# A change to a kernel

A Trainium2 kernel in raw Bass. Each change is traced through the code before it is run; then its result is given, and at the end why.

## The inputs

From the reference program:

~~~python
D_MODEL = 1024
BATCH = 1
SEQ = 512
DEPTH = 2
N_EVEN = (DEPTH + 1) // 2
N_ODD = DEPTH // 2
RMS_EPS = 1e-6
D_FF = 2816
MAX_POS_OFFSET = 1024
GLA_HEADS = 4
GLA_DK = 128
GLA_DV = 256
GLA_QK = GLA_HEADS * GLA_DK
GLA_V = GLA_HEADS * GLA_DV
GLA_GATE_RANK = 16
GLA_GATE_NORMALIZER = 16.0
GLA_CHUNK = 64
SSM_HEADS = 16
SSM_HEADDIM = 64
SSM_DINNER = SSM_HEADS * SSM_HEADDIM
SSM_GROUPS = 4
SSM_DSTATE = 128
SSM_CONV = 4
SSM_CHUNK = 64
SSM_CONV_DIM = SSM_DINNER + 2 * SSM_GROUPS * SSM_DSTATE
AB_SPLITS = (GLA_QK, GLA_QK, GLA_V, GLA_V, GLA_GATE_RANK, SSM_DINNER, SSM_CONV_DIM, SSM_HEADS)
AB_IN = sum(AB_SPLITS)
AB_CAT = GLA_V + SSM_DINNER
MLA_HEADS = 8
MLA_Q_RANK = 384
MLA_KV_RANK = 256
MLA_NOPE = 128
MLA_ROPE = 64
MLA_V = 128
MLA_QK = MLA_NOPE + MLA_ROPE
MLA_DOWN = MLA_Q_RANK + MLA_KV_RANK + MLA_ROPE
ROPE_THETA = 10000.0
ATTN_BLOCK = 128
kernel_name = "hybrid_gla_ssd_mla_macaron"
~~~

The reference program's inputs, by name, type and shape:

~~~text
x: float32 [1, 512, 1024]
positions: int32 [1, 512]
ffn1_pre_norm: float32 [2, 1024]
ffn1_w_gate: float32 [2, 1024, 2816]
ffn1_w_up: float32 [2, 1024, 2816]
ffn1_w_down: float32 [2, 2816, 1024]
ffn1_post_norm: float32 [2, 1024]
mix_pre_norm: float32 [2, 1024]
mix_post_norm: float32 [2, 1024]
ffn2_pre_norm: float32 [2, 1024]
ffn2_w_gate: float32 [2, 1024, 2816]
ffn2_w_up: float32 [2, 1024, 2816]
ffn2_w_down: float32 [2, 2816, 1024]
ffn2_post_norm: float32 [2, 1024]
ab_w_in: float32 [1, 1024, 6176]
gla_w_gate2: float32 [1, 16, 512]
gla_b_gate2: float32 [1, 512]
gla_norm: float32 [1, 256]
ssm_conv_w: float32 [1, 4, 2048]
ssm_conv_b: float32 [1, 2048]
ssm_dt_bias: float32 [1, 16]
ssm_a_log: float32 [1, 16]
ssm_d: float32 [1, 16]
ssm_norm: float32 [1, 1024]
ab_w_out: float32 [1, 2048, 1024]
mla_w_down: float32 [1, 1024, 704]
mla_q_norm: float32 [1, 384]
mla_w_uq: float32 [1, 384, 1536]
mla_kv_norm: float32 [1, 256]
mla_w_ukv: float32 [1, 256, 2048]
mla_w_o: float32 [1, 1024, 1024]
~~~

## The kernel

This version passes the check below. Parts that the changes do not touch are left out, as marked.

~~~python
from contextlib import ExitStack
import numpy as np
import concourse.bass as bass
from concourse import mybir
F32 = mybir.dt.float32
F32R = mybir.dt.float32r
I32 = mybir.dt.int32
U8 = mybir.dt.uint8
ALU = mybir.AluOpType
ACT = mybir.ActivationFunctionType
AX_X = mybir.AxisListType.X
ds = bass.ds
P = 128
T = 512
NC = T // P
# ... lines 16 to 23 left out
GH, GDV = 4, 256
RANK = 16
SPANS = (64, 32, 16, 8, 4, 2, 1)
SH, SV, SG = 16, 64, 4
A_LOW, A_LOW_AGAIN, DT_ROWS = 64, 96, 64
# ... lines 29 to 56 left out
    for name, count in (("even_out", 6), ("odd_out", 4)):
        inner |= set(range(stages[name][0], stages[name][0] + count))
    user, buffer, before = [None] * RING, [], []
# ... lines 60 to 70 left out
    at = {}
# ... lines 72 to 100 left out
def build_trunk(nc, dram, out):
# ... lines 102 to 108 left out
    with ExitStack() as ctx:
        def sb(name, shape, dt=F32):
            return ctx.enter_context(nc.sbuf_tensor(name, shape, dt))
        def sem(name):
            return ctx.enter_context(nc.semaphore(name))
# ... lines 114 to 116 left out
        ident = sb("ident", [P, P])
        ones = sb("ones", [P, P])
# ... lines 119 to 123 left out
        temps, = parts(("temps", 8, T, F32))
# ... lines 125 to 139 left out
        normed, update = parts(("normed", DK, T, F32), ("update", DK, T, F32))
# ... lines 141 to 165 left out
        def rows(region, at, count=1):
# ... lines 167 to 179 left out
        V_ROWS, G_ROWS, Q, K, LOG_A, SMALL = 0, 8, 16, 20, 24, 28
# ... lines 181 to 187 left out
        small, dt_rows, far1, far2, exp_cum = [rows(a_rows, n)[0:DT_ROWS, :] for n in (SMALL, 29, 43, 38, 39)]
        cum_early = rows(a_rows, 42)[0:DT_ROWS, :]
        gate2 = rows(a_rows, 32)
        HALF_P = P // 2
        MASKS = len(SPANS) * HALF_P + P
# ... lines 193 to 195 left out
        ssm_cols = early_rows[:, 0, 272:272 + 14 * SH].rearrange("p (n h) -> p n h", h=SH)
        token_rows = [early_rows[:, 1, c * 256:c * 256 + 256] for c in range(2)] + [late_rows[:, 0, c * 256:c * 256 + 256] for c in range(2)]
        token_pair = late_rows[:, 0, :]
        scores = temps[:, 6, :].rearrange("p (c t) -> p c t", c=NC)
        k_dec = [temps[:, 4 + b, :] for b in range(2)]
        gla_far = [temps[:, 7, 0:3 * P], late_rows[:, 1, 0:2 * P], late_rows[:, 1, 2 * P:3 * P]]
# ... lines 202 to 218 left out
            return 2 * g + m if m < 2 else 4 * m + g
        gain_row = temps[0:1, 6:8, :].rearrange("p a t -> p (a t)")
        x_dt = temps[:, 0:2, :].rearrange("p a (b v) -> p (a b) v", b=2)
# ... lines 222 to 232 stand in the diff
        cos, sin, krope = rows(a_rows, 28), rows(a_rows, 29), rows(a_rows, 30)
        rope_swapped = [rows(update, 3 + i) for i in range(MH // 2)]
        causal, turn_mat = rows(a_rows, 31)[:, 0:P], rows(a_rows, 31)[:, P:2 * P]
        angle = [rows(a_rows, row) for row in (42, 43, 30)]
        latent_squares = [temps[:, row, :] for row in (0, 1, None, 4, 5, 6) if row is not None]
        rstd_rows = temps[:, 7, :]
# ... lines 239 to 241 left out
        PROBS_AT = {3: 0, 2: T, 0: T + 3 * P, 1: 2 * T}
# ... lines 243 to 248 left out
        ssm_chunk_decay = mixer_cols[0:DT_ROWS, 160:164]
        head_sums, group_sums = mixer_cols[:, 164:168], mixer_cols[:, 168:172]
        ps = ctx.enter_context(nc.psum_tensor("ps", [P, 8, T], F32))
# ... lines 252 to 280 left out
        log_a_ready = sem("log_a_ready")
        gla_diff, gla_decay, gla_factors = sem("gla_diff"), sem("gla_decay"), sem("gla_factors")
        gla_products, gla_merged, far_taken = sem("gla_products"), sem("gla_merged"), sem("far_taken")
# ... lines 284 to 289 stand in the diff
        decay_exp, decay_ready = sem("decay_exp"), sem("decay_ready")
        near_done, y_far_done, y_far_taken, y_gated = sem("near_done"), sem("y_far_done"), sem("y_far_taken"), sem("y_gated")
        group_squares, y_scaled, group_turned = sem("group_squares"), sem("y_scaled"), sem("group_turned")
# ... lines 293 to 308 left out
        for kind, _, m, at, _ in odd_tiles:
# ... lines 310 to 315 left out
        FAR = [(0, 1), (1, 2), (2, 3), (0, 2), (1, 3), (0, 3)]
        even_at, tile_end, gates_end = plan_even()
# ... lines 318 to 321 left out
        def _(sp):
# ... lines 323 to 328 left out
            def load_gain_pre(s):
# ... lines 330 to 332 left out
                sp.dma_start(gain_pre[:, :], dram["gains"][s:s + 1, :].to_broadcast([P, D])).then_inc(gain_pre_in, 16)
            def load_gain_post(s):
# ... lines 335 to 338 left out
                sp.dma_start(gain_post[:, :], dram["gains"][N_SUB + s:N_SUB + s + 1, :].to_broadcast([P, D])).then_inc(gain_post_in, 16)
# ... lines 340 to 362 left out
        def _(pool):
            nc.gpsimd.memset(ones[:, :], 1.0).then_inc(consts_made, 1)
# ... lines 365 to 374 left out
            def power(n, to):
                pool.wait_ge(mean_ready, n + 1)
                nc.gpsimd.tensor_tensor(to, mean[:, :], minus_half[:, :], ALU.pow).then_inc(rstd_col_ready, 1)
# ... lines 378 to 401 left out
        def _(act):
            steps = [0]
            def after(ins):
                steps[0] += 1
                ins.then_inc(act_step, 1)
                act.wait_ge(act_step, steps[0])
            def copy(to, source, scale=1.0):
                return nc.scalar.activation(to, source, ACT.Copy, scale=scale)
            def split_high(n):
# ... lines 411 to 413 left out
                copy(w_hi[buffer_of[n]][:, :], raw[n % RAW][:, :]).then_inc(hi_done, 1)
            squares = [0]
            def mean_square(source, to):
# ... lines 417 to 420 left out
                nc.scalar.activation(junk[n % 2][:, :], source, ACT.Square, scale=1.0 / 32.0, accum_out=to).then_inc(square_done, 1)
# ... lines 422 to 439 left out
            def high_of_h(b, c):
                for half in range(2):
                    act.wait_ge(turned, 8 * b + 2 * c + half + 1)
                    copy(chunk(h_hi, c, half), four(ps[:, 2 * (c % 2) + half, :])).then_inc(h_hi_ready, 1)
            def boundary(b):
# ... lines 445 to 474 left out
                if b == ODD:
                    act.dma_start(angle[0].bitcast(I32), dram["positions"].to_broadcast([P, T])).then_inc(odd_in, 16)
# ... lines 477 to 496 left out
            def ffn(f, s):
                first = first_slot[s]
                for tile in range(FT):
# ... lines 500 to 504 left out
                    copy(rows(a_hi, tile), rows(a_rows, FT + tile)).then_inc(a_hi_ready, 1)
                out_stage(s, last_slot[s] + RING)
            def even():
# ... lines 508 to 523 left out
                def take_blocks(place):
                    while upcoming["block"] < 4 and 32 * (upcoming["block"] + 1) <= place:
                        b = upcoming["block"]
                        for c in range(NC):
                            wait_tokens(b, c, stream + 4 * b + 4)
                            if b % 2 == 0:
                                copy(rows(a_rows, V_ROWS + 2 * b + c), ps[:, c, :]).then_inc(vg_taken, 1)
# ... lines 531 to 543 left out
                def conv_to(place):
                    while upcoming["tile"] < 16 and tile_end[upcoming["tile"]] <= place:
                        n = upcoming["tile"]
                        of = conv_column(n)
                        act.wait_ge(slot_done, stream + tile_end[n] // 8)
                        if n >= 8:
                            act.wait_ge(near_done, 4 * (n // 4 - 1))
                        nc.scalar.activation(rows(a_rows, conv_row(n)), ps[:, conv_bank(n), :], ACT.Identity,
                                             bias=conv_b[:, of:of + 1], scale=conv_w[:, of, 3:4]).then_inc(conv_started, 1)
                        upcoming["tile"] += 1
# ... lines 554 to 565 left out
                def clear(place):
                    take_blocks(place)
                    conv_to(place)
                    take_z(place)
# ... lines 570 to 577 left out
                def cat_high(k, gain):
                    copy(cat[:, cat_hi_row[k], :], ps[:, 6 + k % 2, :], gain).then_inc(cat_hi_ready, 1)
# ... lines 580 to 587 left out
                def head(h):
                    log_a = rows(a_rows, h + LOG_A)
                    def decay_of(h, j):
                        act.wait_ge(gla_diff, h * 8 + (j + 1))
                        nc.scalar.activation(scaled[j % 2], scaled[j % 2], ACT.Exp, scale=1.0 / 16.0).then_inc(gla_decay, 1)
# ... lines 593 to 601 left out
                    nc.scalar.activation(scaled[0][:, 0:3 * P], scaled[0][:, 0:3 * P], ACT.Exp, scale=1.0 / 16.0).then_inc(gla_decay, 1)
# ... lines 603 to 608 left out
                    copy(gla_far_rest, ps[:, 7, 0:3 * P]).then_inc(far_taken, 1)
# ... lines 610 to 619 left out
                def group(g):
# ... lines 621 to 627 left out
                    def exponential(r):
                        clear(even_at["decay", g, r])
                        act.wait_ge(diff_taken, 4 * g + r + 1)
                        nc.scalar.activation(decay[g][r], decay[g][r], ACT.Exp).then_inc(decay_exp, 1)
# ... lines 632 to 637 left out
                    keep_up(even_at["x", g] + 4)
                    clear(even_at["x", g] + 7)
                    turn_group(g - 1) if g else turn_head(GH - 1)
                    clear(even_at["decay", g, 0] if g + 1 < SG else even_at["x", g] + 9)
# ... lines 642 to 645 left out
                    conv_to(tile_end[4 * g + 3])
                    silu_bc(g)
                    keep_up(even_at["cb", g])
# ... lines 649 to 659 stand in the diff
                        head_row(g + 1, 0)
                        head_row(g + 1, 1)
                    act.wait_ge(y_gated, g + 1)
# ... lines 663 to 669 left out
                    for c in range(NC):
                        copy(token_rows[c], token_rows[c], rstd_col[:, c:c + 1]).then_inc(y_scaled, 1)
# ... lines 672 to 680 left out
                nc.scalar.activation(far1, far1, ACT.Exp, scale=-1.0)
                nc.scalar.activation(a_log, a_log, ACT.Exp).then_inc(dt_act, 1)
                act.wait_ge(logit_ready, GH)
                after(nc.scalar.activation(temps[:, 0:GH, :], temps[:, 0:GH, :], ACT.Exp, scale=-1.0))
                nc.scalar.activation(a_rows[:, 34:34 + GH, :], temps[:, 0:GH, :], ACT.Ln, bias=1.0).then_inc(softplus_ready, 1)
                act.wait_ge(dt_signal, 2)
                nc.scalar.activation(cum_early, far2, ACT.Ln).then_inc(dt_act, 1)
                take(6)
                split_to(-16)
                take(7)
                split_to(-8)
                take(8)
# ... lines 693 to 699 stand in the diff
                for h in range(1, GH):
                    head(h)
                for g in range(SG):
# ... lines 703 to 705 left out
                out_stage(EVEN, upcoming["slot"], (even_at["group_turn", SG - 1] - 320) // 8)
            def odd():
                first = first_slot[ODD]
                def take_latent(n):
                    act.wait_ge(slot_done, first + n + 1)
                    source = ps[:, first_bank(n), :]
                    if LATENT_BLOCK[n] is None:
                        copy(rows(a_rows, KROPE_RAW), source).then_inc(krope_taken, 1)
# ... lines 714 to 717 left out
                    copy(latent_hi[:, of, :], source, latent_gain[:, of:of + 1]).then_inc(latent_hi_ready, 1)
# ... lines 719 to 724 left out
                def take_q(u):
                    i, m, source = wait_tile(u)
                    copy(rows(a_rows, QROPE + i if m == 0 else QN + 2 * i + m - 1), source).then_inc(q_taken, 1)
                def take_v(u):
                    i, c, source = wait_tile(u)
                    copy(rows(a_rows, VT + 2 * c + i), source, rstd_col[:, c:c + 1]).then_inc(v_taken, 1)
                def swap(i):
                    act.wait_ge(rope_done, i + 2)
                    source = rows(a_rows, QROPE + i)
                    act.dma_start(rope_swapped[i][0:64, :], source[64:128, :]).then_inc(rope_swap, 16)
                    act.dma_start(rope_swapped[i][64:128, :], source[0:64, :]).then_inc(rope_swap, 16)
# ... lines 736 to 743 left out
                def turned_probs(n, start, stop):
                    a, b, c = SCORE_BANKS[n % 2]
                    for part, (at, bank, width) in list(enumerate(((0, a, T), (T, b, T), (2 * T, a, 2 * P))))[start:stop]:
                        act.wait_ge(probs_turned, 3 * n + part + 1)
                        copy(probs_t[:, at:at + width], ps[:, bank, 0:width]).then_inc(turned_act, 1)
                def output_high(n):
                    act.wait_ge(att_done, n + 1)
                    copy(rows(o_hi, n), ps[:, SCORE_BANKS[n % 2][2], :]).then_inc(o_hi_ready, 1)
# ... lines 752 to 796 left out
            act.dma_start(ident[:, :], dram["ident"]).then_inc(consts_in, 16)
# ... lines 798 to 814 left out
        def _(pe):
            def products(bank, n, column, hi, lo, first, last, at=0):
                b = buffer_of[n]
                w_h, w_l = w_hi[b][:, column:column + P], w_lo[b][:, column:column + P]
                to = ps[:, bank, at:at + hi.shape[-1]]
# ... lines 820 to 855 left out
            def first_four(s):
                first = first_slot[s]
                if s == 0:
                    warm(6)
                    pe.wait_ge(gain_row_in, 16)
                    for half in range(2):
                        nc.tensor.matmul(ps[:, 4 + half, :], ones[0:1, :], gain_row[:, half * T:half * T + T], start=True, stop=True).then_inc(gain_spread, 1)
# ... lines 863 to 949 left out
            def even():
# ... lines 951 to 977 left out
                def gates(g):
                    first = stream + gates_end[g] // 8 - 2
                    for n in range(2):
                        slot_ready(first + n)
                        b = buffer_of[first + n]
                        for c in range(NC):
                            if (n, c % 2) == (0, 0):
                                pe.wait_ge(conv_done, 4 * g + c // 2 + 1)
                            to = ps[:, z_bank(g, c // 2), (c % 2) * 256:(c % 2) * 256 + 256]
                            for part in range(4):
# ... lines 988 to 990 left out
                                last = nc.tensor.matmul(to, h_lo[:, block, cols], w_hi[b][:, of], start=False, stop=(block, c % 2) == (DK - 1, 1))
# ... lines 992 to 997 left out
                def projections():
# ... lines 999 to 1016 left out
                    yield from first_half(s, block_source, lambda index: pe.wait_ge(cat_lo_ready, index + 1))
                projecting = projections()
                def project_to(place):
                    while placed[0] < place:
# ... lines 1021 to 1035 stand in the diff
                    pe.wait_ge(head_gated, 4 * h + 4)
                    for m in range(2):
                        for c in range(NC):
                            last = nc.tensor.transpose(ps[:, 6 + m, c * P:c * P + P], token_rows[c][:, m * P:m * P + P], ident[:, :])
                        last.then_inc(head_turned, 1)
                def turn_group(g):
                    pe.wait_ge(y_scaled, 4 * g + 4)
                    for m in range(2):
                        for c in range(NC):
                            last = nc.tensor.transpose(ps[:, 6 + m, c * P:c * P + P], token_rows[c][:, m * P:m * P + P], ident[:, :])
                        last.then_inc(group_turned, 1)
                def head(h):
                    for j in range(len(SPANS)):
                        project_to(even_at["level", h, j])
# ... lines 1050 to 1057 left out
                    if h:
                        project_to(even_at["head_turn", h - 1])
                        turn_head(h - 1)
                    project_to(even_at["own", h])
# ... lines 1062 to 1072 left out
                    if h == 1:
                        pe.wait_ge(cols_ready, 2)
# ... lines 1075 to 1084 left out
                    for ic in range(NC):
                        to = ps[:, 6 + ic // 2, (ic % 2) * GDV:(ic % 2) * GDV + GDV]
# ... lines 1087 to 1094 left out
                def group(g):
                    x_rows = [rows(a_rows, conv_row(4 * g + m)) for m in range(2)]
                    b_row, c_row = [rows(a_rows, conv_row(4 * g + m)) for m in (2, 3)]
                    def decays(first):
# ... lines 1099 to 1103 left out
                        else:
                            pe.wait_ge(diff_taken, n)
# ... lines 1106 to 1111 left out
                    def near(r):
                        project_to(even_at["near", g, r])
                        pe.wait_ge(decay_ready, 4 * g + r + 1)
                        for c in range(NC):
                            to = ps[:, 6 + c // 2, (c % 2) * 256 + r * SV:(c % 2) * 256 + r * SV + SV]
                            last = nc.tensor.matmul(to, decay[g][r][:, c * P:c * P + P], x_dt[:, c, r * SV:r * SV + SV], start=False,
                                                    stop=r == 3 and c % 2 == 1)
                        last.then_inc(near_done, 1)
                    project_to(even_at["x", g])
# ... lines 1121 to 1125 left out
                    for c in range(NC):
                        for m in range(2):
                            last = nc.tensor.transpose(ps[:, 4 + c // 2, (c % 2) * 256 + m * P:(c % 2) * 256 + m * P + P],
                                                       x_rows[m][:, c * P:c * P + P], ident[:, :])
                    last.then_inc(x_turned, 1)
                    project_to(even_at["x", g] + 7)
                    turn_group(g - 1) if g else turn_head(GH - 1)
                    decays(0)
                    project_to(even_at["cb", g])
                    pe.wait_ge(bc_silu, g + 1)
                    pe.wait_ge(cat_lo_ready, 2 * GH + 2 * g)
# ... lines 1137 to 1145 stand in the diff
                    pe.wait_ge(cb_far_taken, g + 1)
                    decays(2)
                    pe.wait_ge(skip_ready, g + 1)
                    for c in range(NC):
                        for m in range(2):
                            at = (c % 2) * 256 + m * P
# ... lines 1152 to 1166 stand in the diff
                pe.wait_ge(even_in, 48)
                pe.wait_ge(small_taken, 1)
                pe.wait_ge(tile_taken, QK0 + 3)
# ... lines 1170 to 1177 left out
                project_to(even_at["group_turn", SG - 1])
# ... lines 1179 to 1182 left out
            def odd():
# ... lines 1184 to 1192 left out
                def norm_sums(n, source, bank, chunks):
                    pe.wait_ge(latent_summed, n + 1)
                    for column, c in enumerate(chunks):
                        last = nc.tensor.matmul(ps[:, bank, column:column + 1], source[:, c * P:c * P + P], ones[:, 0:1], start=True, stop=True)
# ... lines 1197 to 1256 left out
                def turned_block(n, bank, at, kc, queries):
                    for place, qt in enumerate(queries):
                        source = probs[n % 2][:, PROBS_AT[qt] + kc * P:PROBS_AT[qt] + kc * P + P]
# ... lines 1260 to 1285 left out
                nc.tensor.matmul(ps[:, 3, :], ones[:, :], other[1], start=True, stop=True).then_inc(spread_ready, 1)
# ... lines 1287 to 1335 left out
        def _(dve):
# ... lines 1337 to 1342 left out
            def after(ins):
                signal(ins)
                settle()
            def tt(to, a, b, op):
                return nc.vector.tensor_tensor(to, a, b, op)
            def ts(to, a, s1, s2, op0, op1=ALU.bypass):
                return nc.vector.tensor_scalar(to, a, s1, s2, op0, op1) if s2 is not None else nc.vector.tensor_scalar(to, a, s1, None, op0)
# ... lines 1350 to 1360 left out
            def update1(b, c):
                dve.wait_ge(square_done, squares_before(b, "F", c))
                ts(stat(MEANF, b, c), stat(SSF0, b, c), stat(SSF1, b, c), EPS, ALU.add, ALU.add).then_inc(meanf_ready, 1)
                stt(chunk(update, c, 1), four(ps[:, 4 + c, :]), 1.0 if b - 1 in (EVEN, ODD) else 0.5, four(gain_post[:, T:D]),
                    ALU.mult, ALU.mult).then_inc(update1_done, 1)
            def add_update(b, c):
# ... lines 1367 to 1369 left out
                for half in range(2):
                    part = four(x[:, c, half * T:half * T + T])
                    stt(part, chunk(update, c, half), stat(RF, b, c), part, ALU.mult, ALU.add).then_inc(x_ready, 1)
            def mean_x(b, c):
                dve.wait_ge(square_done, squares_before(b, "X", c))
                ts(stat(MEANX, b, c), stat(SSX0, b, c), stat(SSX1, b, c), EPS, ALU.add, ALU.add).then_inc(meanx_ready, 1)
# ... lines 1376 to 1460 left out
            def ffn(f, s):
                first = first_slot[s]
                for tile in range(FT):
                    dve.wait_ge(silu_done, FT * f + tile + 1)
                    dve.wait_ge(slot_done, first + 2 * tile + 2)
                    tt(rows(a_rows, FT + tile), rows(a_rows, tile), ps[:, (5 + 2 * tile) % 8, :], ALU.mult).then_inc(a_ready, 1)
# ... lines 1467 to 1470 left out
                    tt(rows(a_lo, tile), rows(a_rows, FT + tile), rows(a_hi, tile).bitcast(F32), ALU.subtract).then_inc(a_lo_ready, 1)
                out_stage(s, last_slot[s] + RING)
            def even():
# ... lines 1474 to 1479 left out
                def conv_to(place):
                    while upcoming["tile"] < 16 and tile_end[upcoming["tile"]] <= place:
                        n = upcoming["tile"]
                        of, row = conv_column(n), rows(a_rows, conv_row(n))
                        dve.wait_ge(conv_started, n + 1)
                        for back in (1, 2, 3):
                            if back > 1:
                                dve.wait_ge(conv_step, 2 * n + back - 1)
                            stt(row[:, back:T], ps[:, conv_bank(n), 0:T - back], conv_w[:, of, 3 - back:4 - back], row[:, back:T],
                                ALU.mult, ALU.add).then_inc(conv_step if back < 3 else conv_done, 1)
                        upcoming["tile"] += 1
# ... lines 1491 to 1503 left out
                def logits():
                    dve.wait_ge(decay_logits, 1)
                    for h in range(GH):
                        row = rows(a_rows, LOG_A + h)
                        after(ts(row, ps[:, 4 + h, :], gla_bias[:, h:h + 1], None, ALU.add))
                        stt(temps[:, h, :], row, -1.0, row, ALU.mult, ALU.max).then_inc(logit_ready, 1)
                def log_decay(h):
                    row = rows(a_rows, LOG_A + h)
                    after(stt(row, row, 0.0, rows(a_rows, 34 + h), ALU.min, ALU.subtract))
                    for c in range(NC):
                        part = row[:, c * P:c * P + P]
                        last = nc.vector.tensor_tensor_scan(part, ones[:, :], part, 0.0, ALU.mult, ALU.add)
                    last.then_inc(log_a_ready, 1)
                def step_sizes():
                    dve.wait_ge(dt_act, 2)
                    after(stt(far2, far2, 1.0, far1, ALU.subtract, ALU.subtract))
                    after(tt(cum_early, cum_early, far2, ALU.subtract))
                    after(stt(dt_rows, dt_rows, 0.0, cum_early, ALU.max, ALU.add))
                    after(ts(cum_early, dt_rows, a_log, -1.0, ALU.mult, ALU.mult))
                    for c in range(NC):
                        part = cum_early[:, c * P:c * P + P]
                        last = nc.vector.tensor_tensor_scan(part, ones[0:DT_ROWS, :], part, 0.0, ALU.mult, ALU.add)
                    last.then_inc(dt_cum, 1)
                    dve.wait_ge(dt_cum, 1)
# ... lines 1528 to 1538 stand in the diff
                        span = SPANS[j]
                        blocks = log_a.rearrange("p (n w t) -> p n w t", w=2, t=span)
                        to = scaled[j % 2].rearrange("p (n w t) -> p n w t", w=2, t=span)
                        if j >= 2:
                            dve.wait_ge(gla_factors, h * 8 + (j - 1))
                        middle = blocks[:, :, 0, span - 1:span].to_broadcast([P, T // (2 * span), span])
                        tt(to[:, :, 0, :], middle, blocks[:, :, 0, :], ALU.subtract)
                        tt(to[:, :, 1, :], blocks[:, :, 1, :], middle, ALU.subtract).then_inc(gla_diff, 1)
                    def factors(j):
# ... lines 1548 to 1554 left out
                        tt(other[j % 2][:, 0:T // 2].rearrange("p (n t) -> p n t", t=SPANS[j]), half(q, 1), half(scaled[j % 2], 1), ALU.mult)
                        tt(half(k_dec[j % 2], 0), half(k, 0), half(scaled[j % 2], 0), ALU.mult).then_inc(gla_factors, 1)
                    def merge(j):
                        if h and j == 0:
                            dve.wait_ge(gla_out, h)
                        if j < len(SPANS):
                            dve.wait_ge(gla_products, h * 9 + j + 1)
                            span = SPANS[j]
                            to = scores.rearrange("p c (n w t) -> p c n w t", w=2, t=span)[:, :, :, 1, :]
                            mask = level_mask[:, j * HALF_P:(j + 1) * HALF_P]
                            source = ps[:, 4 + j % 2, 0:T // 2].rearrange("p (c n t) -> p c n t", c=NC, t=span)
                            shape = [P, NC, HALF_P // span, span]
                            mask = mask.rearrange("p (n t) -> p n t", t=span).unsqueeze(1).to_broadcast(shape)
                        else:
                            dve.wait_ge(gla_products, h * 9 + 8)
                            to, mask = scores, level_mask[:, MASKS - P:MASKS].unsqueeze(1).to_broadcast([P, NC, P])
                            source = ps[:, 5, :].rearrange("p (c t) -> p c t", c=NC)
                        if h or j:
                            dve.wait_ge(gla_merged, h * 8 + j)
                        nc.vector.copy_predicated(to, mask, source).then_inc(gla_merged, 1)
# ... lines 1575 to 1582 left out
                    for j in range(len(SPANS) + 1):
# ... lines 1584 to 1589 left out
                        if j < len(SPANS):
                            keep_up(even_at["level", h, j] - AHEAD)
                        if j == 7:
                            chunks = log_a.rearrange("p (c t) -> p c t", c=NC)[:, 0:3, :]
                            dve.wait_ge(gla_factors, h * 8 + 7)
                            tt(scaled[0][:, 0:3 * P].rearrange("p (c t) -> p c t", c=3), chunks[:, :, P - 1:P].to_broadcast([P, 3, P]),
# ... lines 1596 to 1603 stand in the diff
                    dve.wait_ge(gla_decay, h * 8 + 8)
                    dve.wait_ge(gla_products, h * 9 + 7)
                    tt(other[0][:, P:T], q[:, P:T], scaled[1][:, P:T], ALU.mult)
                    signal(tt(k_dec[0][:, 0:3 * P], k[:, 0:3 * P], scaled[0][:, 0:3 * P], ALU.mult))
                    merge(6)
                    settle()
                    ts(k_dec[1][:, P:2 * P], k_dec[0][:, P:2 * P], chunk_decay[:, 2:3], None, ALU.mult)
                    after(ts(k_dec[1][:, 0:P], k_dec[0][:, 0:P], chunk_decay[:, 1:2], None, ALU.mult))
                    ts(k_dec[1][:, 2 * P:3 * P], k_dec[1][:, 0:P], chunk_decay[:, 2:3], None, ALU.mult).then_inc(gla_factors, 1)
                    if h:
                        turn_head(h - 1)
                    keep_up(even_at["own", h] - 2)
                    merge(7)
                    if h == 1:
                        log_decay(2)
# ... lines 1619 to 1625 stand in the diff
                    keep_up(even_at["far", h])
                def head_mean(h):
                    dve.wait_ge(head_squares, 4 * h + 4)
                    ts(mean[:, :], head_sums, EPS, None, ALU.add).then_inc(mean_ready, 1)
                def group(g):
                    heads = slice(4 * g, 4 * g + 4)
                    def columns(n, count):
                        return ssm_cols[:, n:n + count, heads].unsqueeze(3).to_broadcast([P, count, 4, SV])
                    def by_head(block, count):
                        return block.rearrange("p (c h v) -> p c h v", c=count, h=4)
                    def difference(r):
                        n = 4 * g + r
                        conv_to(even_at["decay", g, r])
                        dve.wait_ge(diff_ready, n // 2 + 1)
                        ts(decay[g][r], ps[:, DECAY_BANKS[r], :], 0.0, None, ALU.min).then_inc(diff_taken, 1)
# ... lines 1641 to 1652 stand in the diff
                    last.then_inc(skip_ready, 1)
                    if g == 0:
                        gate_last_head()
                    conv_to(even_at["x", g] + 7)
                    turn_group(g - 1) if g else turn_head(GH - 1)
                    difference(0)
                    difference(1)
# ... lines 1660 to 1678 stand in the diff
                    dve.wait_ge(y_far_done, g + 1)
                    if g:
                        dve.wait_ge(group_turned, 2 * g)
                    tt(by_head(token_rows[1], 1), by_head(ps[:, 4, 0:256], 1), columns(5, 1), ALU.mult)
                    tt(by_head(token_pair, 2), by_head(ps[:, 5, :], 2), columns(6, 2), ALU.mult).then_inc(y_far_taken, 1)
# ... lines 1684 to 1686 left out
                    tt(token_rows[0], ps[:, 6, 0:256], z_of(g, 0), ALU.mult)
                    tt(token_rows[1], token_rows[1], ps[:, 6, 256:512], ALU.add)
                    after(tt(token_pair, token_pair, ps[:, 7, :], ALU.add))
                    tt(token_rows[1], token_rows[1], z_of(g, 1), ALU.mult)
                    tt(pair, pair, z_row(g, 1).rearrange("p (c v) -> p c v", c=2), ALU.mult).then_inc(y_gated, 1)
                    dve.wait_ge(group_squares, 4 * g + 4)
                    ts(mean[:, :], group_sums, EPS, None, ALU.add).then_inc(mean_ready, 1)
# ... lines 1694 to 1701 left out
                after(nc.vector.tensor_copy(rows(a_rows, SMALL), ps[:, first_bank(0), :]))
                ts(dt_rows, small, dt_bias, None, ALU.add).then_inc(small_taken, 1)
                dve.wait_ge(small_taken, 1)
                stt(far1, dt_rows, -1.0, dt_rows, ALU.mult, ALU.max).then_inc(dt_signal, 1)
# ... lines 1706 to 1711 left out
                dve.wait_ge(dt_act, 1)
                ts(far2, far1, 1.0, None, ALU.add).then_inc(dt_signal, 1)
# ... lines 1714 to 1723 left out
                dve.wait_ge(cols_ready, 2)
                nc.vector.tensor_copy(cum, cum_early).then_inc(sources_ready, 1)
                ts(source_rows, cum_early, source_scale, source_bias, ALU.mult, ALU.add).then_inc(sources_ready, 1)
# ... lines 1727 to 1730 left out
            def odd():
                def angles(quarter, row):
# ... lines 1733 to 1738 left out
                    ts(row, angle[1], -PI_BELOW, None, ALU.max).then_inc(angle_ready, 1)
# ... lines 1740 to 1752 left out
                def mean_square(n, bank, columns):
                    dve.wait_ge(sums_ready, n + 1)
                    ts(mean[:, :], ps[:, bank, 0:NC], 1.0 / columns, EPS, ALU.mult, ALU.add).then_inc(mean_ready, 1)
                def rotate(j, bank):
                    source = rows(a_rows, QROPE + j - 1 if j else KROPE_RAW)
# ... lines 1758 to 1761 left out
                    tt(other[1], ps[:, bank, :], sin, ALU.mult).then_inc(rope_taken, 1)
                    after(tt(other[0], source, cos, ALU.mult))
                    tt(source if j else krope, other[0], other[1], ALU.add).then_inc(rope_done, 1)
                def take_k(u):
                    kind, i, m, block, bank = odd_tiles[u]
                    dve.wait_ge(*tile_signals[u])
                    tt(rows(a_rows, KN + 2 * i + m), ps[:, bank, :], rstd_rows, ALU.mult).then_inc(k_taken, 1)
                def maxima(n):
                    for g, group in enumerate(SCORE_GROUPS):
# ... lines 1771 to 1773 left out
                        near = ps[:, bank, qt * P:qt * P + P * len(group)]
                        if len(group) == 1:
                            after(tt(near, near, causal, ALU.add))
                        else:
                            near = near.rearrange("p (j t) -> p j t", t=P)
# ... lines 1779 to 1782 left out
                        columns = slice(group[0][2], group[-1][2] + 1)
                        stt(peak_bias[:, columns], peak[:, columns], -1.0, score_scale[:, columns], ALU.mult, ALU.mult).then_inc(bias_ready, 1)
# ... lines 1785 to 1791 left out
                def output_low(n):
                    dve.wait_ge(o_hi_ready, n + 1)
                    tt(rows(o_lo, n), ps[:, SCORE_BANKS[n % 2][2], :], rows(o_hi, n).bitcast(F32), ALU.subtract).then_inc(o_lo_ready, 1)
# ... lines 1795 to 1819 left out
                ts(score_scale, rstd_q, SCORE_SCALE, None, ALU.mult).then_inc(scale_ready, 1)
# ... lines 1821 to 1944 left out
~~~

## The check

Each version is built for the chip and then run in the instruction-level simulator with its race detector on. The run must end, and the outputs must be finite and agree with the reference within bounds. A version can fail by a data race, a semaphore race, a deadlock, NaN or inf, wrong values, a read of memory that it has not written, or a refusal by the build. The simulator fills memory that was never written with NaN and refuses most reads of bytes that still belong to an earlier tile.

## Change 1, to the kernel above

~~~diff
--- before.py
+++ after.py
@@ -222,11 +222,13 @@
         cb = temps[:, 2, :].rearrange("p (c t) -> p c t", c=NC)
         SPARE_ROWS = (12, 12, 28, 16)
         decay = [[temps[:, 3, :], temps[:, 4, :]] + [rows(a_rows, SPARE_ROWS[g] + b) for b in range(2)] for g in range(SG)]
-        cb_far = [temps[:, 5, 0:3 * P], temps[:, 6, 0:2 * P], temps[:, 5, 3 * P:T]]
+        b_by_token = temps[:, 5, 0:3 * P]
+        last_token = temps[:, 6, 0:P]
         skip = [temps[:, 6, 2 * P + m * P:2 * P + m * P + P] for m in range(2)]
         cum = temps[0:DT_ROWS, 7, :]
         source_rows = late_rows[0:DT_ROWS, 1, :]
         x_far = rows(a_rows, 20, 3).rearrange("p (n v) -> p n v", v=256)
+        ssm_states = [x_far[:, 3 + n, :] for n in range(3)]
         head_rows = rows(a_rows, 23)
         QN, QROPE, KN, VT, KROPE_RAW = 0, 8, 12, 20, 27
         LATENT_BLOCK = (QR, QR + 1, None, 0, 1, 2)
@@ -284,6 +286,8 @@
         gla_out, head_squares, head_gated, head_turned = sem("gla_out"), sem("head_squares"), sem("head_gated"), sem("head_turned")
         dt_signal, dt_act, dt_cum, dt_far = sem("dt_signal"), sem("dt_act"), sem("dt_cum"), sem("dt_far")
         cols_turned, cols_ready, sources_ready = sem("cols_turned"), sem("cols_ready"), sem("sources_ready")
+        last_ready, totals_spread, totals_ready = sem("last_ready"), sem("totals_spread"), sem("totals_ready")
+        sums_done, first_state, ssm_ready = sem("sums_done"), sem("first_state"), sem("ssm_ready")
         x_turned, x_taken, x_far_ready, skip_ready = sem("x_turned"), sem("x_taken"), sem("x_far_ready"), sem("skip_ready")
         cb_ready, cb_taken, cb_far_taken = sem("cb_ready"), sem("cb_taken"), sem("cb_far_taken")
         head_row_ready, diff_ready, diff_taken = sem("head_row_ready"), sem("diff_ready"), sem("diff_taken")
@@ -649,11 +653,13 @@
                     act.wait_ge(cb_ready, g + 1)
                     if g:
                         act.wait_ge(y_far_done, g)
-                    copy(temps[:, 6, 0:2 * P], ps[:, 4, 0:2 * P])
-                    copy(temps[:, 5, :], ps[:, 7, :]).then_inc(cb_far_taken, 1)
+                    copy(b_by_token, ps[:, 7, 0:3 * P]).then_inc(cb_far_taken, 1)
                     exponential(2)
                     exponential(3)
                     keep_up(even_at["near", g, 1])
+                    clear(even_at["near", g, 2])
+                    act.wait_ge(sums_done, g + 1)
+                    copy(ssm_states[0], ps[:, 4, 0:256]).then_inc(first_state, 1)
                     keep_up(even_at["near", g, 3])
                     keep_up(max(even_at["near", g, 3] + 7, gates_end[g]))
                     if g + 1 < SG:
@@ -693,7 +699,6 @@
                 split_to(0)
                 head(0)
                 act.wait_ge(dt_cum, 1)
-                nc.scalar.activation(ssm_chunk_decay, cum_early[:, P - 1:T:P], ACT.Exp)
                 nc.scalar.activation(exp_cum, cum_early, ACT.Exp)
                 act.wait_ge(dt_cum, 2)
                 nc.scalar.activation(far1[:, 0:3 * P], far1[:, 0:3 * P], ACT.Exp).then_inc(dt_act, 1)
@@ -1021,15 +1026,15 @@
                         next(projecting)
                         placed[0] += 1
                 def turn_dt():
-                    pe.wait_ge(dt_far, 1)
+                    pe.wait_ge(dt_act, 3)
                     pe.wait_ge(cat_lo_ready, 2)
-                    for n in range(14):
+                    for n in range(11):
                         part = slice(32 * (n % 2), 32 * (n % 2) + SH)
                         if n < 8:
                             source = (dt_rows if n < 4 else exp_cum)[part, (n % 4) * P:(n % 4) * P + P]
                         else:
                             jc, ic = FAR[n - 8]
-                            source = {1: far1[part, jc * P:jc * P + P], 2: far2[part, jc * P:jc * P + P], 3: far2[part, 2 * P:3 * P]}[ic - jc]
+                            source = far1[part, jc * P:jc * P + P]
                         last = nc.tensor.matmul(ps[:, 6 + n % 2, n // 2 * SH:n // 2 * SH + SH], source, ident[part, part], start=True, stop=True)
                     last.then_inc(cols_turned, 1)
                 def turn_head(h):
@@ -1137,9 +1142,12 @@
                     pe.wait_ge(diff_taken, 4 * g + 1)
                     for c in range(NC):
                         nc.tensor.matmul(ps[:, 6, c * P:c * P + P], b_row[:, c * P:c * P + P], c_row[:, c * P:c * P + P], start=True, stop=True)
-                    for jc, (bank, at) in enumerate(((7, 0), (4, 0), (7, 3 * P))):
-                        last = nc.tensor.matmul(ps[:, bank, at:at + T - (jc + 1) * P], b_row[:, jc * P:jc * P + P], c_row[:, (jc + 1) * P:T],
-                                                start=True, stop=True)
+                    if g == 0:
+                        pe.wait_ge(last_ready, 1)
+                        nc.tensor.matmul(ps[:, 7, 3 * P:3 * P + 2 * SH], last_token, ssm_cols[:, 5:7, :].rearrange("p n h -> p (n h)"),
+                                         start=True, stop=True).then_inc(totals_spread, 1)
+                    for c in range(NC - 1):
+                        last = nc.tensor.transpose(ps[:, 7, c * P:c * P + P], b_row[:, c * P:c * P + P], ident[:, :])
                     last.then_inc(cb_ready, 1)
                     project_to(even_at["skip", g])
                     pe.wait_ge(cb_taken, g + 1)
@@ -1152,15 +1160,19 @@
                             nc.tensor.matmul(ps[:, 6 + c // 2, at:at + P], x_rows[m][:, c * P:c * P + P], skip[m], start=(c % 2, m) == (0, 0), stop=False)
                     near(0)
                     near(1)
+                    project_to(even_at["near", g, 2])
+                    pe.wait_ge(x_far_ready, g + 1)
+                    pe.wait_ge(diff_taken, 4 * g + 4)
+                    for c in range(NC - 1):
+                        last = nc.tensor.matmul(ps[:, 4 + c // 2, (c % 2) * 256:(c % 2) * 256 + 256], b_by_token[:, c * P:c * P + P], x_far[:, c, :],
+                                                start=c % 2 == 0, stop=c != 0)
+                    last.then_inc(sums_done, 1)
                     near(2)
                     near(3)
-                    pe.wait_ge(x_far_ready, g + 1)
-                    pe.wait_ge(diff_taken, 4 * g + 4)
+                    pe.wait_ge(ssm_ready, g + 1)
                     for ic in range(1, NC):
                         to = ps[:, 4 + ic // 2, (ic % 2) * 256 if ic > 1 else 0:(ic % 2) * 256 + 256 if ic > 1 else 256]
-                        for jc in range(ic):
-                            at = (ic - 1 if jc == 0 else ic - 2 if jc == 1 else 0) * P
-                            last = nc.tensor.matmul(to, cb_far[jc][:, at:at + P], x_far[:, FAR.index((jc, ic)), :], start=jc == 0, stop=jc == ic - 1)
+                        last = nc.tensor.matmul(to, c_row[:, ic * P:ic * P + P], ssm_states[ic - 1], start=ic != 3, stop=ic != 2)
                     last.then_inc(y_far_done, 1)
                 first_four(s)
                 project_to(-32)
@@ -1528,11 +1540,6 @@
                     chunks = cum_early.rearrange("p (c t) -> p c t", c=NC)[:, 0:3, :]
                     tt(far1[:, 0:3 * P].rearrange("p (c t) -> p c t", c=3), chunks[:, :, P - 1:P].to_broadcast([DT_ROWS, 3, P]),
                        chunks, ALU.subtract).then_inc(dt_cum, 1)
-                def far_step_sizes():
-                    dve.wait_ge(dt_act, 3)
-                    ts(far2[:, P:2 * P], far1[:, P:2 * P], ssm_chunk_decay[:, 2:3], None, ALU.mult)
-                    after(ts(far2[:, 0:P], far1[:, 0:P], ssm_chunk_decay[:, 1:2], None, ALU.mult))
-                    ts(far2[:, 2 * P:3 * P], far2[:, 0:P], ssm_chunk_decay[:, 2:3], None, ALU.mult).then_inc(dt_far, 1)
                 def head(h):
                     log_a, q, k = rows(a_rows, h + LOG_A), rows(a_rows, h + Q), rows(a_rows, h + K)
                     def differences(j):
@@ -1596,8 +1603,6 @@
                                chunks, ALU.subtract).then_inc(gla_diff, 1)
                         if j >= 2:
                             merge(j - 2)
-                        if j == 5 and h == 1:
-                            far_step_sizes()
                     if h:
                         dve.wait_ge(vg_taken, 8 if h < 3 else 16)
                         gate()
@@ -1619,7 +1624,7 @@
                         log_decay(3)
                         dve.wait_ge(cols_turned, 1)
                         for odd_n in range(2):
-                            nc.vector.tensor_copy(ssm_cols[:, odd_n::2, :], ps[:, 6 + odd_n, 0:7 * SH].rearrange("p (n h) -> p n h", h=SH)).then_inc(cols_ready, 1)
+                            nc.vector.tensor_copy(ssm_cols[:, odd_n:11:2, :], ps[:, 6 + odd_n, 0:(6 - odd_n) * SH].rearrange("p (n h) -> p n h", h=SH)).then_inc(cols_ready, 1)
                     if h == 0:
                         log_decay(1)
                         step_sizes()
@@ -1641,12 +1646,22 @@
                     def with_cb(r):
                         dve.wait_ge(decay_exp, 4 * g + r + 1)
                         tt(decay[g][r], decay[g][r], temps[:, 2, :], ALU.mult).then_inc(decay_ready, 1)
+                    def states():
+                        dve.wait_ge(totals_ready, 1)
+                        dve.wait_ge(first_state, g + 1)
+                        for n, source in ((1, ps[:, 4, 256:512]), (2, ps[:, 5, 0:256])):
+                            after(tt(by_head(ssm_states[n], 1), by_head(ssm_states[n - 1], 1), columns(10 + n, 1), ALU.mult))
+                            last = tt(ssm_states[n], ssm_states[n], source, ALU.add)
+                            if n == 1:
+                                after(last)
+                        last.then_inc(ssm_ready, 1)
                     dve.wait_ge(x_turned, g + 1)
                     if g:
                         dve.wait_ge(y_far_done, g)
                     for half in range(2):
                         tt(by_head(temps[:, half, :], 2), by_head(ps[:, 4 + half, :], 2), columns(2 * half, 2), ALU.mult).then_inc(x_taken, 1)
                     if g == 0:
+                        tt(last_token, ones[:, :], ident[:, P - 1:P].to_broadcast([P, P]), ALU.mult).then_inc(last_ready, 1)
                         head_mean(GH - 1)
                     for m in range(2):
                         last = ts(skip[m], ident[:, :], mixer_cols[:, 86 + 2 * g + m:87 + 2 * g + m], None, ALU.mult)
@@ -1660,19 +1675,22 @@
                     conv_to(even_at["cb", g])
                     dve.wait_ge(cb_ready, g + 1)
                     tt(cb, ps[:, 6, :].rearrange("p (c t) -> p c t", c=NC), tri.unsqueeze(1).to_broadcast([P, NC, P]), ALU.mult).then_inc(cb_taken, 1)
+                    if g == 0:
+                        dve.wait_ge(totals_spread, 1)
+                        nc.vector.tensor_copy(ssm_cols[:, 11:13, :].rearrange("p n h -> p (n h)"), ps[:, 7, 3 * P:3 * P + 2 * SH]).then_inc(totals_ready, 1)
                     split_to(even_at["cb", g])
                     dve.wait_ge(cb_taken, g + 1)
                     with_cb(0)
                     with_cb(1)
                     dve.wait_ge(x_taken, 2 * g + 2)
-                    for n, count in ((0, 3), (3, 2), (5, 1)):
-                        last = tt(x_far[:, n:n + count, :].rearrange("p c (h v) -> p c h v", h=4), x_dt[:, 0:count, :].rearrange("p c (h v) -> p c h v", h=4),
-                                  columns(8 + n, count), ALU.mult)
-                    last.then_inc(x_far_ready, 1)
+                    tt(x_far[:, 0:3, :].rearrange("p c (h v) -> p c h v", h=4), x_dt[:, 0:3, :].rearrange("p c (h v) -> p c h v", h=4),
+                       columns(8, 3), ALU.mult).then_inc(x_far_ready, 1)
                     difference(2)
                     difference(3)
                     with_cb(2)
                     with_cb(3)
+                    conv_to(even_at["near", g, 2])
+                    states()
                     keep_up(even_at["near", g, 1])
                     keep_up(even_at["near", g, 3] + 7)
                     pair = token_pair.rearrange("p (c v) -> p c v", c=2)
~~~

### Trace

1. The diff, hunk by hunk.
- H1: `cb_far` goes. New are `b_by_token` = `temps[:, 5, 0:384]`, `last_token` = `temps[:, 6, 0:128]`, `ssm_states` = `x_far[:, 3:6]`.
- H2: six new semaphores.
- H3 (ACT group): one copy from bank 7; a new copy of bank 4 into `ssm_states[0]` after `sums_done`.
- H4: the Exp into `ssm_chunk_decay` goes.
- H5: `turn_dt` waits `dt_act` 3, and runs 11 matmuls.
- H6 (PE): for g = 0 a matmul into `ps[:, 7, 384:416]`; three transposes into `ps[:, 7, 0:384]`.
- H7 (PE): sums into banks 4 and 5; far products from `ssm_states`.
- H8, H9: `far_step_sizes` and its call go.
- H10: the `ssm_cols` copy covers 11 columns.
- H11 (DVE): `states()`, and the write of `last_token`.
- H12 (DVE): bank 7 totals copied to `ssm_cols[:, 11:13]`; one `x_far` product; `states()` is called.

2. `turn_dt`. ACT increments `dt_act` at `a_log` (1), `cum_early` Ln (2), and the `far1[:, 0:3 * P]` Exp (3). The wait at 3 covers `far1`. For n = 8, 9, 10, `FAR` gives jc = 0, 1, 2. Even n fill six slots of bank 6 and odd n five of bank 7. `0:11:2` has 6 entries and `1:11:2` has 5, matching `(6 - odd_n) * SH`. Shapes agree. `dt_far` keeps no printed waiter.

3. Values. Columns 4..7 hold exp(cum) per chunk, and 8..10 the decay to the chunk end. `last_token[k, m]` is 1 only for k = 127, so the matmul spreads row 127 of columns 5 and 6, the total decay of chunks 1 and 2. `columns(10 + n, 1)` reads 11 for n = 1 and 12 for n = 2. So state1 = state0·decay1 + sum1 and state2 = state1·decay2 + sum2. `c_row` as lhsT contracts over the state dimension, and columns 5, 6, 7 scale afterwards. The recurrence is the intended one.

4. PSUM flags. Sums: c = 0 writes bank 4 0:256 with start; c = 1 writes bank 4 256:512 without start; c = 2 writes bank 5 0:256 with start. The Trainium skill, "PSUM — Partial Sum Buffer", states that a first matmul clears the written-bits of the whole bank and that a later matmul overwrites where bits are clear. So c = 1 overwrites. Far: ic = 1 bank 4 with start, ic = 2 bank 5 0:256 with start, ic = 3 bank 5 256:512 overwrites. In bank 7 the fp32 transposes write columns 0:384, and a clear leaves the data in 384:416 intact.

5. `last_token`. `temps[:, 6]` also holds `scores`. DVE writes `last_token` after `x_turned` ≥ 1, which PE signals from a transpose issued after head 3's matmuls; the Trainium skill, "TensorE: Matmul & The Clock Gate", states that matmuls complete in program order. `skip` lies at 256:512, disjoint from 0:128. PE reads after `last_ready`. The operand `ssm_cols[:, 5:7]` is covered by `pe.wait_ge(cols_ready, 2)` if that line stands after the copies in PE order; the wait is printed under `h == 1`, which precedes every group.

6. Bank 7 at g = 0: who touches it after `cb_ready` = 1?
- PE: the totals matmul (`totals_spread` = 1), then transposes c = 0, 1, 2, the last raising `cb_ready` to 1.
- ACT: `act.wait_ge(cb_ready, g + 1)`, then `copy(b_by_token, ps[:, 7, 0:3 * P]).then_inc(cb_far_taken, 1)`.
- DVE: `dve.wait_ge(cb_ready, g + 1)`, the `cb` product from bank 6, `dve.wait_ge(totals_spread, 1)`, then `tensor_copy(..., ps[:, 7, 3 * P:3 * P + 2 * SH])`.

Against PE's transposes DVE is ordered by `cb_ready`. Against ACT's read, is there an order? ACT does not wait on `totals_ready` or `cb_taken`; DVE does not wait on `cb_far_taken` before its copy. Both are released by the same increment and both read bank 7 on all 128 partitions. The PSUM page cited in step 4 states that a ScalarE read with a VectorE read on one bank and quadrant raises the collision error, at disjoint columns too. In the passing code ACT read banks 4 and 7 while DVE read bank 6 only. This pair is new and unordered.

7. The same read against PE's next writes to bank 7. PE goes on with `pe.wait_ge(cb_taken, g + 1)`, `pe.wait_ge(cb_far_taken, g + 1)`, `decays(2)`, `pe.wait_ge(skip_ready, g + 1)`, then skip matmuls into `ps[:, 6 + c // 2, at:at + P]`. For c = 3, m = 1: at = 256 + 128 = 384, so bank 7 columns 384:512, which contain 384:416. Which wait orders DVE's copy before that write?
- `cb_taken` = 1 comes from the instruction before the copy.
- `cb_far_taken` comes from ACT.
- `skip_ready` = 1 comes earlier in DVE's group.
- `decays(2)` waits `diff_taken` at n; the definition of n is left out. DVE's `difference(2)` waits `diff_ready` 2, which the second decay pair must produce, so PE cannot be waiting beyond 2, and both increments precede the copy.
- `totals_ready` is waited on only by DVE, in `states()`.

No printed wait closes it. So far as the printed lines show, nothing orders PE's write of the same bytes after DVE's read; unless a left-out line does, this is a write-after-read race in PSUM.

8. Banks 4 and 5 in the sums. PE waits `diff_taken` ≥ 4g + 4 (4, 8, 16 for g = 0, 1, 3) and `x_far_ready`, the waits that guarded these banks for the old far products, so DVE's earlier reads are done. ACT reads bank 4 0:256 after `sums_done`; DVE reads bank 4 256:512 only after `first_state`, so the two are serial. PE rewrites banks 4 and 5 after `ssm_ready`, which follows both. Whether `project_to(even_at["near", g, 2])` uses these banks is decided in lines left out.

9. `ssm_states` across groups. ACT's write at g follows `act.wait_ge(y_far_done, g)`, DVE's follows `dve.wait_ge(y_far_done, g)`. Inside `states()`, each read-after-write has `after`. `b_by_token` is rewritten after `y_far_done` ≥ g, later than the sums of g − 1; PE reads it after `cb_far_taken`.

10. Cycles. `sums_done` needs `x_far_ready` and `diff_taken` 4g + 4, both raised by DVE before `states()`. `first_state` needs ACT past `exponential(3)` and `clear(even_at["near", g, 2])`; PE projects to that place before the sums, and DVE runs `conv_to` for it before `states()`. `near(2)` needs `decay_ready` from `with_cb(2)`, also earlier. The printed lines form no cycle.

11. Weighing. Shapes, flags, values and counts hold, and the new operands are SBUF or single PSUM inputs on engines that may read them. The new DVE read of `ps[:, 7, 384:416]` at g = 0 is unordered with ACT's read of the same bank (step 6) and, unless a left-out line orders it, with PE's skip matmul over the same bytes (step 7). The missing order holds on every schedule and is met in the first group. The run is expected to stop with a data race on PSUM bank 7.

Verdict before the run: it fails with a data race (chance of passing: 6 in 100).

### Result

The version failed with a data race.

~~~text
PsumBankConflict: PSUM bank conflict (core 0): Activation READ(ps) and the earlier DVE READ(ps) both use PSUM bank 7, partitions 0-31, and nothing orders them: the earlier instruction is DVE instruction #474 and engine Activation is only synchronized with DVE instructions through #472.
Prior Instruction I-15593 : DVE TensorCopy wait:S[totals_spread]>=1 out=[dt.float32@early_rows_set+448:[[1024, 128], [1, 32]]] in=[dt.float32@ps_set+3968:[[4096, 128], [1, 32]]]  update:S[totals_ready]++1
Current Instruction I-1673 : ACT Activation wait:S[cb_ready]>=1 out=[dt.float32@temps_set+2560:[[4096, 128], [1, 384]]] in=[dt.float32@ps_set+3584:[[4096, 128], [1, 384]], 0, 1, 0] func=ActivationFunctionType.Copy  update:S[cb_far_taken]++1
~~~

## Trying a fix

Steps 6 and 7 found this: DVE I-15593, signalling `totals_ready`, and ACT I-1673, signalling `cb_far_taken`, read bank 7 unordered. An ACT wait on `totals_ready` orders both reads; PE's existing `cb_far_taken` wait then also protects columns 384:416 from its skip matmul.

~~~diff
--- before.py
+++ after.py
@@ -654,4 +654,5 @@
                     if g:
                         act.wait_ge(y_far_done, g)
+                    act.wait_ge(totals_ready, 1)
                     copy(b_by_token, ps[:, 7, 0:3 * P]).then_inc(cb_far_taken, 1)
                     exponential(2)
~~~

DVE's totals copy needs only work that ACT passed before this wait, so no printed cycle arises, and later groups find the count already at 1. The remaining risk is a fault hidden so far: `states()` stands before `keep_up(even_at["near", g, 1])`, while PE must project to `near` 2 first. If DVE's earlier `split_to` falls short of that place, the run deadlocks. That likely holds, though its lines are left out. Chance of passing: 73 in 100.

The patched version passed the check.

The pass confirms that the wait cures the fault in the simulator; the patched version was not run on a chip. What it gives up is the overlap of the two reads at g = 0. In later groups the wait is already met and orders nothing new. The forecast's deadlock risk over `split_to` and the `near` 2 place was a guess at left-out lines, and the run did not meet it.

## Why change 1 failed

The rule comes from the Trainium skill, "PSUM — Partial Sum Buffer": two engines may not access one bank and quadrant at once, even two readers at disjoint columns. Before the change ACT also read bank 7 here, but DVE's read after `cb_ready` was of bank 6. By that page a chip would be harmed whenever the two reads overlap in time: a collision error and mostly wrong read data (not run).

The trace in hindsight. Step 6 decided it and named the exact pair that the message reports.

Step 7's suspected write-after-read race against PE's skip matmul over columns 384:512 is not shown by any run. It rested partly on the left-out lines of `decays`, as the step said, and on those behind `project_to(even_at["skip", g])`, which the step did not mention; the patched version orders that pair through `cb_far_taken`. Step 5 relied on PE's call order of heads before groups, which is left out. Steps 8 and 10 left `project_to`, `keep_up` and parts of `clear` to unprinted lines. The patched version's pass settles those doubts, and the values and flags of steps 3 and 4, for the simulator only.

To carry over. When a change adds a ScalarE or VectorE access to a PSUM bank, even to spare columns, list every other engine that touches the same quadrants of that bank in the same window and find an order between each pair, read against read included. Two engines released by the same TensorE semaphore are not ordered with each other by that release alone.
